# Attention phase: packed 64-column V tiles, with the two heads of a pair weighed into separate partition halves of PSUM

A Trainium2 kernel in raw Bass, reviewed for correctness before it was run.

## The reference

~~~python
import jax, jax.numpy as jnp
from jax import lax
import numpy as np
D_MODEL = 1024
BATCH = 1
SEQ = 4096
DEPTH = 2
N_A_LAYERS = DEPTH // 2
N_B_LAYERS = DEPTH - N_A_LAYERS
POOL_WINDOWS = (2, 4, 8, 16)
N_POOL_GROUPS = len(POOL_WINDOWS)
POOL_GROUP = D_MODEL // N_POOL_GROUPS
MAX_POOL = max(POOL_WINDOWS)
HEAD_DIM = 64
N_Q_HEADS = D_MODEL // HEAD_DIM
N_KV_HEADS = 4
Q_PER_KV = N_Q_HEADS // N_KV_HEADS
WINDOW = 128
BLOCK = 128
ROPE_THETA = 10000.0
N_GROUPS = 4
EXPERTS_PER_GROUP = 8
N_EXPERTS = N_GROUPS * EXPERTS_PER_GROUP
TOP_K_IN_GROUP = 2
D_EXPERT = 512
PLE_DIM = 256
EPS = 1e-6
kernel_name = 'yoco_pool_swa_sink_hier_moe_ple'
def rmsnorm(x, g):
    xf = x.astype(jnp.float32)
    y = xf * lax.rsqrt(jnp.mean(xf * xf, axis=-1, keepdims=True) + EPS)
    return (y * g.astype(jnp.float32)).astype(x.dtype)
def rope_tables(positions):
    inv = ROPE_THETA ** (-jnp.arange(0, HEAD_DIM, 2, dtype=jnp.float32) / HEAD_DIM)
    ang = positions.astype(jnp.float32)[..., None] * inv
    return jnp.cos(ang)[:, :, None, :], jnp.sin(ang)[:, :, None, :]
def apply_rope(x, cos, sin):
    xf = x.astype(jnp.float32)
    x1, x2 = jnp.split(xf, 2, axis=-1)
    out = jnp.concatenate([x1 * cos - x2 * sin, x2 * cos + x1 * sin], axis=-1)
    return out.astype(x.dtype)
def pool_mixer(hn, w_pool, scale):
    B, S, D = hn.shape
    xg = hn.reshape(B, S, N_POOL_GROUPS, POOL_GROUP).astype(jnp.float32)
    c = jnp.cumsum(xg, axis=1)
    c = jnp.pad(c, ((0, 0), (MAX_POOL, 0), (0, 0), (0, 0)))
    t = jnp.arange(S)
    means = []
    for gi, w in enumerate(POOL_WINDOWS):
        win_sum = c[:, MAX_POOL:, gi] - c[:, MAX_POOL - w:MAX_POOL - w + S, gi]
        cnt = jnp.minimum(t + 1, w).astype(jnp.float32)
        means.append(win_sum / cnt[None, :, None])
    d = (jnp.stack(means, axis=2) - xg).astype(hn.dtype)
    y = jnp.einsum('bsgc,gce->bsge', d, w_pool).reshape(B, S, D)
    return y * scale
def shared_kv(h, g_kv, w_k, w_v, cos, sin):
    B, S, _ = h.shape
    hn = rmsnorm(h, g_kv)
    k = apply_rope((hn @ w_k).reshape(B, S, N_KV_HEADS, HEAD_DIM), cos, sin)
    v = (hn @ w_v).reshape(B, S, N_KV_HEADS, HEAD_DIM)
    return k, v
def banded_blocks(t, nb):
    B = t.shape[0]
    tp = jnp.pad(t, ((0, 0), (BLOCK, 0), (0, 0), (0, 0)))
    tb = tp.reshape(B, nb + 1, BLOCK, N_KV_HEADS, HEAD_DIM)
    return jnp.concatenate([tb[:, :-1], tb[:, 1:]], axis=2)
def swa_sink_attention(hn, w_q, w_o, sinks, k, v, cos, sin):
    B, S, D = hn.shape
    nb = S // BLOCK
    q = apply_rope((hn @ w_q).reshape(B, S, N_Q_HEADS, HEAD_DIM), cos, sin)
    q = (q * (HEAD_DIM ** -0.5)).reshape(B, nb, BLOCK, N_KV_HEADS, Q_PER_KV, HEAD_DIM)
    kb = banded_blocks(k, nb)
    vb = banded_blocks(v, nb)
    s = jnp.einsum('bnqkgd,bnjkd->bnkgqj', q, kb).astype(jnp.float32)
    i = jnp.arange(BLOCK)[:, None]
    j = jnp.arange(2 * BLOCK)[None, :]
    rel = i + BLOCK - j
    band = (rel >= 0) & (rel < WINDOW)
    valid = (jnp.arange(nb)[:, None, None] > 0) | (j >= BLOCK)[None]
    mask = (band[None] & valid)[None, :, None, None]
    s = jnp.where(mask, s, -jnp.inf)
    sink = sinks.astype(jnp.float32).reshape(1, 1, N_KV_HEADS, Q_PER_KV, 1, 1)
    m = jnp.maximum(jnp.max(s, axis=-1, keepdims=True), sink)
    e = jnp.exp(s - m)
    pr = (e / (jnp.sum(e, axis=-1, keepdims=True) + jnp.exp(sink - m))).astype(vb.dtype)
    o = jnp.einsum('bnkgqj,bnjkd->bnqkgd', pr, vb).reshape(B, S, N_Q_HEADS * HEAD_DIM)
    return o @ w_o
def hierarchical_moe(hn, w_grp, b_grp, w_exp_r, b_exp_r, w_gate, w_up, w_down):
    B, S, D = hn.shape
    T = B * S
    xt = hn.reshape(T, D)
    gl = (xt @ w_grp).astype(jnp.float32) + b_grp.astype(jnp.float32)
    gp = jax.nn.softmax(gl, axis=-1)
    pg, gsel = lax.top_k(gp, 1)
    el = ((xt @ w_exp_r).astype(jnp.float32) + b_exp_r.astype(jnp.float32))
    el = el.reshape(T, N_GROUPS, EXPERTS_PER_GROUP)
    el_sel = jnp.take_along_axis(el, gsel[:, :, None], axis=1)[:, 0]
    top_logit, eidx = lax.top_k(el_sel, TOP_K_IN_GROUP)
    gates = pg * jax.nn.softmax(top_logit, axis=-1)
    expert_id = gsel * EXPERTS_PER_GROUP + eidx
    flat_e = expert_id.reshape(-1)
    flat_tok = jnp.repeat(jnp.arange(T, dtype=jnp.int32), TOP_K_IN_GROUP)
    flat_g = gates.reshape(-1)
    order = jnp.argsort(flat_e)
    stok = flat_tok[order]
    sg = flat_g[order]
    group_sizes = jnp.bincount(flat_e, length=N_EXPERTS).astype(jnp.int32)
    xs = xt[stok]
    a = jax.nn.silu(lax.ragged_dot(xs, w_gate, group_sizes)) * lax.ragged_dot(xs, w_up, group_sizes)
    y = lax.ragged_dot(a, w_down, group_sizes) * sg[:, None].astype(xs.dtype)
    out = jnp.zeros((T, D), y.dtype).at[stok].add(y)
    return out.reshape(B, S, D).astype(hn.dtype)
def per_layer_embedding(h, p_i, g_ple, w_ple_gate, w_ple_up):
    gate = jax.nn.sigmoid(rmsnorm(h, g_ple) @ w_ple_gate)
    return h + gate * (p_i @ w_ple_up)
def setup_inputs(seed: int = 0) -> dict:
    key = jax.random.key(seed)
    ks = jax.random.split(key, 32)
    f32 = jnp.float32
    def nrm(k, shape, scale):
        return jax.random.normal(k, shape, f32) * scale
    D = D_MODEL
    QD = N_Q_HEADS * HEAD_DIM
    KD = N_KV_HEADS * HEAD_DIM
    positions = (jnp.arange(SEQ, dtype=jnp.int32)[None, :]
                 + jax.random.randint(ks[2], (BATCH, 1), 0, 1024, dtype=jnp.int32))
    return {
        'x': nrm(ks[0], (BATCH, SEQ, D), 1.0),
        'p': nrm(ks[1], (DEPTH, BATCH, SEQ, PLE_DIM), 1.0),
        'positions': positions,
        'g_mix': 1.0 + nrm(ks[3], (DEPTH, D), 0.05),
        'g_ffn': 1.0 + nrm(ks[4], (DEPTH, D), 0.05),
        'pool_w': nrm(ks[5], (N_A_LAYERS, N_POOL_GROUPS, POOL_GROUP, POOL_GROUP), POOL_GROUP ** -0.5),
        'pool_scale': 1.0 + nrm(ks[6], (N_A_LAYERS, D), 0.1),
        'g_kv': 1.0 + nrm(ks[7], (D,), 0.05),
        'w_k': nrm(ks[8], (D, KD), D ** -0.5),
        'w_v': nrm(ks[9], (D, KD), D ** -0.5),
        'w_q': nrm(ks[10], (N_B_LAYERS, D, QD), D ** -0.5),
        'w_o': nrm(ks[11], (N_B_LAYERS, QD, D), QD ** -0.5),
        'sinks': nrm(ks[12], (N_B_LAYERS, N_Q_HEADS), 0.5),
        'w_group_router': nrm(ks[13], (DEPTH, D, N_GROUPS), D ** -0.5),
        'b_group_router': nrm(ks[14], (DEPTH, N_GROUPS), 0.01),
        'w_expert_router': nrm(ks[15], (DEPTH, D, N_EXPERTS), D ** -0.5),
        'b_expert_router': nrm(ks[16], (DEPTH, N_EXPERTS), 0.01),
        'w_exp_gate': nrm(ks[17], (DEPTH, N_EXPERTS, D, D_EXPERT), D ** -0.5),
        'w_exp_up': nrm(ks[18], (DEPTH, N_EXPERTS, D, D_EXPERT), D ** -0.5),
        'w_exp_down': nrm(ks[19], (DEPTH, N_EXPERTS, D_EXPERT, D), D_EXPERT ** -0.5),
        'g_ple': 1.0 + nrm(ks[20], (DEPTH, D), 0.05),
        'w_ple_gate': nrm(ks[21], (DEPTH, D, D), D ** -0.5),
        'w_ple_up': nrm(ks[22], (DEPTH, PLE_DIM, D), 0.5 * PLE_DIM ** -0.5),
        'g_final': 1.0 + nrm(ks[23], (D,), 0.05),
    }
def reference(x, p, positions, g_mix, g_ffn, pool_w, pool_scale, g_kv, w_k, w_v, w_q, w_o, sinks,
              w_group_router, b_group_router, w_expert_router, b_expert_router,
              w_exp_gate, w_exp_up, w_exp_down, g_ple, w_ple_gate, w_ple_up, g_final):
    cos, sin = rope_tables(positions)
    h = x
    k_sh = None
    v_sh = None
    for i in range(DEPTH):
        hn = rmsnorm(h, g_mix[i])
        if i < N_A_LAYERS:
            h = h + pool_mixer(hn, pool_w[i], pool_scale[i])
        else:
            jb = i - N_A_LAYERS
            h = h + swa_sink_attention(hn, w_q[jb], w_o[jb], sinks[jb], k_sh, v_sh, cos, sin)
        h = h + hierarchical_moe(rmsnorm(h, g_ffn[i]), w_group_router[i], b_group_router[i],
                                 w_expert_router[i], b_expert_router[i],
                                 w_exp_gate[i], w_exp_up[i], w_exp_down[i])
        h = per_layer_embedding(h, p[i], g_ple[i], w_ple_gate[i], w_ple_up[i])
        if i == N_A_LAYERS - 1:
            k_sh, v_sh = shared_kv(h, g_kv, w_k, w_v, cos, sin)
    return rmsnorm(h, g_final)
_drawn_inputs = setup_inputs
def setup_inputs(seed=0):
    import zlib
    import numpy as np
    out = dict(_drawn_inputs(seed))
    spreads = {}
    factors = {'g_kv': 4.008,
     'sinks': 24.594,
     'b_group_router': 3.15,
     'b_expert_router': 2.951,
     'g_ple': 5.188}
    for name, (base, spread) in spreads.items():
        noise = np.random.default_rng([zlib.crc32(name.encode()), seed]).standard_normal(out[name].shape)
        drawn = base * np.exp(spread * noise) if base else spread * noise
        out[name] = __import__('jax').numpy.asarray(drawn.astype(out[name].dtype))
    for name, factor in factors.items():
        out[name] = (out[name] * factor).astype(out[name].dtype)
    return out
~~~

## The kernel before

This version passed the check below.

Parts that the change does not touch are left out, as marked.

~~~python
from contextlib import ExitStack
import numpy as np
import concourse.bass as bass
from concourse import mybir
F32 = mybir.dt.float32
BF16 = mybir.dt.bfloat16
I32 = mybir.dt.int32
U32 = mybir.dt.uint32
ALU = mybir.AluOpType
ACT = mybir.ActivationFunctionType
AX_X = mybir.AxisListType.X
P = 128
D = 1024
T = 4096
NT = T // P
KD = D // P
WINDOWS = (2, 4, 8, 16)
POOL_GROUP = D // len(WINDOWS)
TAIL = max(WINDOWS)
HEAD = 64
NQ = 16
NKV = 4
KVW = NKV * HEAD
NGRP = 4
EPG = 8
NE = NGRP * EPG
NLOG = NGRP + NE
F = 512
KF = F // P
PLE = 256
KPLE = PLE // P
EPS = 1e-6
NEG = -1.0e30
MAX_TILES = 2 * NT + NE
WCHUNK = 2048
NCHUNK = 3 * D * F // P // WCHUNK
POOL_CHUNKS = 3
INV_FREQ = (np.float32(10000.0) ** (-np.arange(0, HEAD, 2, dtype=np.float32) / np.float32(HEAD))).astype(np.float32)
# ... lines 39 to 44 left out
class Mem:
# ... lines 46 to 48 left out
    def sb(self, name, shape, dt=F32):
        return self.stack.enter_context(self.nc.sbuf_tensor(f"{self.tag}_{name}", shape, dt))
    def ps(self, name, shape, dt=F32):
        return self.stack.enter_context(self.nc.psum_tensor(f"{self.tag}_ps_{name}", shape, dt))
    def sem(self, name):
        return self.nc.alloc_semaphore(f"{self.tag}_{name}")
    def sems(self, names):
        return [self.sem(n) for n in names.split()]
def row(vec):
    n = vec.shape[0]
    return vec.rearrange("(o n) -> o n", o=1).to_broadcast([P, n])
def mm3(pe, out, lhs_hi, lhs_lo, rhs_hi, rhs_lo, first, last):
    pe.matmul(out, lhs_hi, rhs_hi, start=first, stop=False)
    pe.matmul(out, lhs_hi, rhs_lo, start=False, stop=False)
    return pe.matmul(out, lhs_lo, rhs_hi, start=False, stop=last)
def constants_phase(nc, C):
    with ExitStack() as stack:
# ... lines 66 to 113 left out
        def _(dve):
# ... lines 115 to 123 left out
            for g, w in enumerate(WINDOWS):
                dve.scalar_tensor_tensor(out=C.band[:, g, :], in0=keep[:, g, :], scalar=1.0 / w, in1=C.ident[:],
                                         op0=ALU.mult, op1=ALU.subtract).then_inc(band_ready, 1)
                dve.tensor_tensor(band_first[:, g, :], inv_count[:, g, :], C.ident[:],
                                  ALU.subtract).then_inc(band_ready, 1)
            dve.tensor_copy(C.band_prev[:], band_prev[:])
            dve.wait_ge(band_ready, 15)
# ... lines 131 to 141 left out
def pool_phase(nc, A, C):
    RING = 4
    with ExitStack() as stack:
# ... lines 145 to 233 left out
        def _(act):
            def step(s, r):
                if has(s - 2):
                    act.wait_ge(T_done, s - 1)
                    wait(act, log_done, s - 2)
                    act.activation(hnT[:], ps_T[:], ACT.Copy).then_inc(hnT_done, 1)
                if has(s):
                    act.wait_ge(pool_done, s + 1)
                    wait(act, mix_done, s)
                    act.activation(pooled[:], ps_pool[:], ACT.Copy).then_inc(pooled_done, 1)
                if has(s - 1):
                    act.wait_ge(h1_done, s)
                    wait(act, ssh_done, s - 1)
                    act.activation(junk_h[:], h1[(r - 1) % 2][:], ACT.Square, accum_out=ssh[:]).then_inc(ssh_done, 1)
                if has(s + 1):
                    i = (r + 1) % RING
                    act.wait_ge(rsx_done, s + 2)
                    wait(act, pool_done, s - 1)
                    act.activation(xn[i][:, 0, :], x[i][:], ACT.Copy, scale=rsx[:, i:i + 1]).then_inc(xh_done, 1)
                if has(s - 1):
                    u = (r - 1) % 2
                    act.wait_ge(hn_done, s)
                    wait(act, row_stored[u], done(s - 3, u) if has(s - 3) else 0)
                    act.activation(hrow[u][:, 0:D], hn[:], ACT.Copy).then_inc(hi_done, 1)
                if has(s + 2):
                    i = (r + 2) % RING
# ... lines 260 to 264 left out
        def _(dve):
# ... lines 266 to 272 left out
            def step(s, r):
# ... lines 274 to 293 left out
                if has(s + 1):
                    i = (r + 1) % RING
                    dve.wait_ge(xh_done, s + 2)
                    dve.scalar_tensor_tensor(out=xn[i][:, 1, :], in0=x[i][:], scalar=rsx[:, i:i + 1], in1=xn[i][:, 0, :],
                                             op0=ALU.mult, op1=ALU.subtract).then_inc(xl_done, 1)
                if has(s - 1):
                    dve.wait_ge(hi_done, s)
                    dve.wait_ge(hn_done, s)
                    dve.tensor_tensor(hrow[u][:, D:2 * D], hn[:], hrow[u][:, 0:D], ALU.subtract).then_inc(lo_done, 1)
                if has(s + 2):
                    i = (r + 2) % RING
# ... lines 305 to 351 left out
def route_phase(nc, C, layer):
    with ExitStack() as stack:
# ... lines 354 to 380 left out
        B = 8
# ... lines 382 to 413 left out
        def _(dve):
# ... lines 415 to 419 left out
            L = C.logits
# ... lines 421 to 428 left out
            dve.tensor_tensor(ex[:], gl[:, :, 0:NGRP], gmax[:, :, 0:1].to_broadcast([P, NT, NGRP]),
                              ALU.subtract).then_inc(e_in, 1)
            link(dve.tensor_copy(gsel[:], gidx[:, :, 0]))
            link(dve.tensor_tensor(pen[:], C.iota[:, 0:NGRP].unsqueeze(1).to_broadcast([P, NT, NGRP]),
# ... lines 433 to 442 left out
            link(dve.memset(C.zero[:], 0.0))
            dve.tensor_tensor(ediff[:], emax[:, :, 1], emax[:, :, 0], ALU.subtract).then_inc(e_in, 1)
            for c in (0, 1):
                link(dve.tensor_copy(esel[:, c, :], eidx[:, :, c]))
# ... lines 447 to 514 left out
def experts_phase(nc, A, C, layer):
    with ExitStack() as stack:
# ... lines 517 to 552 left out
        def lo_part(eng, e, u, c, lo_done):
            eng.wait_ge(hi_done, NCHUNK * e + c + 1)
            w = slice(c * WCHUNK, (c + 1) * WCHUNK)
            eng.tensor_tensor(w_lo[u][:, w], raw[:, c, :], w_hi[u][:, w], ALU.subtract).then_inc(lo_done, 1)
        @block.sync
        def _(sp):
# ... lines 559 to 569 left out
        def _(act):
            def split(e, u):
                if not isinstance(e, int):
                    ends = act.value_load(C.ends[0:1, bass.ds(e - 1, 1)], min_val=1, max_val=MAX_TILES - 1)
                for c in range(NCHUNK):
                    act.wait_ge(raw_loaded[c], 16 * (e + 1))
                    if not isinstance(e, int):
                        act.wait_ge((gate_mm, up_mm, down_mm)[c // 2], ends * (1, 2, 2)[c // 2])
                    act.activation(w_hi[u][:, c * WCHUNK:(c + 1) * WCHUNK], raw[:, c, :], ACT.Copy).then_inc(hi_done, 1)
            def store(k, stored):
                act.wait_ge(y_done, 2 * k + 4)
# ... lines 581 to 599 left out
        def _(pool):
# ... lines 601 to 603 left out
            def gather(k):
                at = slice(k, k + 1) if isinstance(k, int) else bass.ds(k, 1)
                pool.tensor_copy(token[:], C.slot_token[:, at]).then_inc(token_done, 1)
                pool.wait_ge(token_done, k + 1)
                pool.sem_inc(token_seen, 1)
# ... lines 609 to 628 left out
        def _(dve):
# ... lines 630 to 635 left out
            def tiles(e):
                first, end = bounds(dve, e)
                with dve.Fori(first, end) as k:
                    dve.wait_ge(silu_done, k + 1)
                    for h in (0, 1):
# ... lines 641 to 644 left out
                        dve.wait_ge(a_mul, 2 * k + h + 1)
                        dve.tensor_tensor(a[:, 1, c], a32[:, c], a[:, 0, c], ALU.subtract).then_inc(a_done, 1)
                        j = slice(h * KF // 2, (h + 1) * KF // 2)
                        dve.wait_ge(aT_mm, 2 * k + h + 1)
# ... lines 649 to 666 left out
        def _(pe):
# ... lines 668 to 673 left out
            def turn_a(k, h):
# ... lines 675 to 679 left out
                mm.then_inc(aT_mm, 1)
            def into_f(ps, u, part, c, rows):
                for j in rows:
                    w = slice((part * KD + j) * F + c.start, (part * KD + j) * F + c.stop)
# ... lines 684 to 717 left out
def split_weights(nc, C, tag, gains, jobs):
    depth = 4
    with ExitStack() as stack:
# ... lines 721 to 727 left out
        def _(sp):
# ... lines 729 to 731 left out
            for n, (sources, _, hi, _) in enumerate(jobs):
                wait(sp, lo_done, n - depth + 1)
                for parts, rows in sources:
                    sp.dma_start(raw[n % depth][parts, 0:hi.shape[1]], rows).then_inc(raw_loaded[n % depth], 16)
        loads = [0] * depth
        landed = []
# ... lines 738 to 741 left out
        def _(act):
            wait(act, gain_done, len(gains))
            for n, (_, gain, hi, _) in enumerate(jobs):
                act.wait_ge(raw_loaded[n % depth], landed[n])
# ... lines 746 to 748 left out
        def _(dve):
            wait(dve, gain_loaded, 16 * len(gains))
            for _, factor, gain in gains:
                dve.tensor_scalar(gain, gain, factor, None, ALU.mult).then_inc(gain_done, 1)
            wait(dve, gain_done, len(gains))
            for n, (_, gain, hi, lo) in enumerate(jobs):
                dve.wait_ge(hi_done, n + 1)
                src = raw[n % depth][:, 0:hi.shape[1]]
                dve.scalar_tensor_tensor(out=lo, in0=src, scalar=1.0 if gain is None else gain, in1=hi,
                                         op0=ALU.mult, op1=ALU.subtract).then_inc(lo_done, 1)
def rotary_tables(nc, A, C, cos, sin):
    magic = float(1.5 * 2 ** 23)
# ... lines 761 to 806 left out
def combine_phase(nc, A, C, layer, out):
    qkv = layer == 0
    with ExitStack() as stack:
# ... lines 810 to 887 left out
        def _(sp):
            if not qkv:
                sp.dma_start(g_final[:], row(A["g_final"])).then_inc(g_loaded, 16)
            def step(s, u, load, head, mid_, tail):
# ... lines 892 to 900 left out
                if tail and qkv:
                    t = s - 1
                    sp.wait_ge(rot_add, 3 * t + 3)
                    sp.dma_start(q_t[t], q_out[:]).then_inc(q_st, 16)
                    sp.wait_ge(v_done, t + 1)
                    sp.dma_start(kv_t[t], kv_out[:]).then_inc(q_st, 16)
                if tail and not qkv:
# ... lines 908 to 919 left out
        def _(pool):
            def step(s, u, load, head, mid_, tail):
                if load:
                    t = s + 2
                    wait(pool, h2_done, t - 1)
                    at = slice(t, t + 1) if isinstance(t, int) else bass.ds(t, 1)
                    pool.tensor_copy(slot[u][:], C.slot_row[:, :, at].rearrange("p c t -> p (c t)")).then_inc(slot_done, 1)
                    pool.wait_ge(slot_done, t + 1)
                    pool.sem_inc(slot_seen, 1)
# ... lines 929 to 941 left out
        def _(act):
            def step(s, u, load, head, mid_, tail):
                v = 1 - u
                if head:
                    t = s + 1
                    act.wait_ge(p_ld[v], done(t, v))
                    wait(act, x_mm, t)
                    act.activation(ph[:, 0, :], p_in[v][:], ACT.Copy).then_inc(ph_done, 1)
                    act.wait_ge(h2_done, t + 1)
                    wait(act, ss3_done, s)
                    wait(act, ss2_done, t)
                    act.activation(junk[:], h2[v][:], ACT.Square, accum_out=ss2[:]).then_inc(ss2_done, 1)
                if head:
                    t = s + 1
                    act.wait_ge(rs2_done, t + 1)
                    act.activation(x[:, 0, :], h2[v][:], ACT.Copy, scale=rs2[:, 0:1]).then_inc(xh_done, 1)
                if mid_:
                    for h in (0, 1):
# ... lines 960 to 966 left out
                    if qkv:
                        act.wait_ge(rs3_done, s + 1)
                        wait(act, x3_mm, s)
                        act.activation(x3[:, 0, :], h3[u][:], ACT.Copy, scale=rs3[:, 0:1]).then_inc(x3h_done, 1)
            steps(act, step)
        @block.vector
        def _(dve):
            if not qkv:
                dve.wait_ge(g_loaded, 16)
            def rotate(t, at, src, dst, heads, n, mm, mm_count, pairs):
                nf = HEAD // 2
                shape = [P, heads, nf]
# ... lines 979 to 991 left out
                for half, op in ((0, ALU.subtract), (1, ALU.add)):
# ... lines 993 to 998 left out
                    last = dve.tensor_tensor(o, i0, i1, op)
                last.then_inc(rot_add, 1)
            def step(s, u, load, head, mid_, tail):
                v = 1 - u
                if head:
# ... lines 1004 to 1012 left out
                    dve.wait_ge(ph_done, t + 1)
                    dve.tensor_tensor(ph[:, 1, :], p_in[v][:], ph[:, 0, :], ALU.subtract).then_inc(pl_done, 1)
                    dve.wait_ge(ss2_done, t + 1)
                    dve.tensor_scalar(ms2[:], ss2[:], 1.0 / D, EPS, ALU.mult, ALU.add).then_inc(ms2_done, 1)
# ... lines 1017 to 1027 left out
                if head:
                    t = s + 1
                    dve.wait_ge(xh_done, t + 1)
                    dve.scalar_tensor_tensor(out=x[:, 1, :], in0=h2[v][:], scalar=rs2[:, 0:1], in1=x[:, 0, :],
                                             op0=ALU.mult, op1=ALU.subtract).then_inc(xl_done, 1)
                def take_x(t):
                    dve.wait_ge(x_mm, t + 1)
# ... lines 1035 to 1060 left out
                if mid_ and qkv:
                    dve.wait_ge(x3h_done, s + 1)
                    dve.scalar_tensor_tensor(out=x3[:, 1, :], in0=h3[u][:], scalar=rs3[:, 0:1], in1=x3[:, 0, :],
                                             op0=ALU.mult, op1=ALU.subtract).then_inc(x3l_done, 1)
                if tail and qkv:
                    t = s - 1
                    at = slice(t, t + 1) if isinstance(t, int) else bass.ds(t, 1)
                    wait(dve, q_st, 32 * t)
                    for h in (0, 1):
                        rotate(t, at, ps_q[h][:], q_out[:, 512 * h:512 * h + 512], 8, h, q_mm, 2 * t + h + 1, True)
                    rotate(t, at, ps_kv[:, 0:KVW], kv_out[:, 0:KVW], NKV, 2, kv_mm, t + 1, False)
                    dve.tensor_copy(kv_out[:, KVW:2 * KVW], ps_kv[:, KVW:2 * KVW]).then_inc(v_done, 1)
            steps(dve, step)
        @block.tensor
        def _(pe):
            def product(dst, lhs, w, kk, c):
                for k in range(kk):
                    mm = mm3(pe, dst, lhs[:, 0, k, :], lhs[:, 1, k, :], w[:, 0, k, c], w[:, 1, k, c], k == 0, k == kk - 1)
                return mm
            def step(s, u, load, head, mid_, tail):
# ... lines 1081 to 1096 left out
                def up(h):
                    c = slice(512 * h, 512 * h + 512)
                    if qkv and h == 0:
                        wait(pe, rot_mul, 3 * (s - 2) + 3)
                        wait(pe, v_done, s - 1)
                    wait(pe, mid_done, 2 * s + h - 1)
                    product(ps_up[h][:], pT[u], wu, KPLE, c).then_inc(up_mm, 1)
# ... lines 1104 to 1139 left out
                    product(ps_q[1][:], x3T, wq, KD, slice(512, 1024)).then_inc(q_mm, 1)
                    if mid_:
                        pe.wait_ge(mid_done, 2 * s + 1)
                    product(ps_kv[:], x3T, wkv, KD, slice(0, 512)).then_inc(kv_mm, 1)
            steps(pe, step)
def attention_phase(nc, A, C):
    NP = NQ // 2
    HALF = NP // 2
    with ExitStack() as stack:
        m = Mem(nc, "att", stack)
        wo = m.sb("wo", [P, 2, KD, D], BF16)
        src = A["w_o"][0].rearrange("(jj s i e) n -> jj i s e n", jj=2, s=2, i=4)
        jobs = [([(slice(0, HEAD), src[c // 4, c % 4, 0]), (slice(HEAD, P), src[c // 4, c % 4, 1])], None,
                 wo[:, 0, c, :], wo[:, 1, c, :]) for c in range(NP)]
        split_weights(nc, C, "aw", [], jobs)
        g_ffn = m.sb("g_ffn", [P, D])
        w_router = m.sb("w_router", [P, KD, NLOG])
        bias = m.sb("bias", [P, NLOG])
        sink = m.sb("sink", [P, NQ])
        q_in = [m.sb(f"q_in{u}", [P, D]) for u in (0, 1)]
        kv_in = [m.sb(f"kv_in{u}", [P, 2 * KVW]) for u in (0, 1)]
        h3 = [m.sb(f"h3_{u}", [P, D]) for u in (0, 1)]
        qT = m.sb("qT", [P, NP, P])
        kT = [m.sb(f"kT{u}", [P, 2, 2, P]) for u in (0, 1)]
        vp = [m.sb(f"v{u}", [P, 2, NKV, P], BF16) for u in (0, 1)]
        W = 2 * P
        score = [m.sb(f"score{c}", [P, 2, W + 1]) for c in range(NP)]
        ER = 4
        ex = [m.sb(f"ex{i}", [P, 2, W + 1]) for i in range(ER)]
        pr = [m.sb(f"pr{i}", [P, 2, 2, W], BF16) for i in (0, 1)]
        prT = [m.sb(f"prT{jj}", [P, 8, HALF, P], BF16) for jj in (0, 1)]
        mx, nmx, esum, rden = (m.sb(n, [P, NQ]) for n in ("mx", "nmx", "esum", "rden"))
        oT = m.sb("oT", [P, 2, KD, P], BF16)
        h4 = [m.sb(f"h4_{u}", [P, D]) for u in (0, 1)]
        hn = m.sb("hn", [P, D])
        hnT = m.sb("hnT", [P, KD, P])
        hrow = [m.sb(f"hrow{u}", [P, 2 * D], BF16) for u in (0, 1)]
        junk = m.sb("junk", [P, D])
        ss, ms, rs = (m.sb(n, [P, 1]) for n in ("ss", "ms", "rs"))
        ps_s = m.ps("s", [P, 2, 2, W])
        ps_p = m.ps("p", [P, 2, 8, P], BF16)
        ps_o = m.ps("o", [P, 2, 512])
        ps_x = m.ps("x", [P, D])
        ps_log, ps_k = ps_o[:, 0, 0:NLOG], ps_o[:, 1, 0:2 * P].rearrange("p (j n) -> p j n", j=2)
        loaded, fixed = m.sems("loaded fixed")
        q_ld, kv_ld, h3_ld, h4_st, row_st = ([m.sem(f"{n}{u}") for u in (0, 1)] for n in ("q_ld", "kv_ld", "h3_ld", "h4_st", "row_st"))
        turn_mm, qT_done, kT_done, vh_done, v_done = m.sems("turn_mm qT_done kT_done vh_done v_done")
        s_mm, top_open, mx_done, nmx_done, e_done, rden_done, ph_done, pl_done, pT_mm, pT_done = m.sems(
            "s_mm top_open mx_done nmx_done e_done rden_done ph_done pl_done pT_mm pT_done")
# ... lines 1189 to 1211 left out
        def _(sp):
            with nc.allow_non_contiguous_dma(reason="sinks in head-pair order, once"):
                for jj in (0, 1):
                    for k in (0, 1):
                        sp.dma_start(sink[:, 8 * jj + k:8 * jj + 8:2],
                                     row(A["sinks"][0][8 * jj + 4 * k:8 * jj + 4 * k + 4])).then_inc(loaded, 16)
            sp.dma_start(q_in[0][:], q_t[0]).then_inc(q_ld[0], 16)
            sp.dma_start(kv_in[0][:], kv_t[0]).then_inc(kv_ld[0], 16)
            sp.dma_start(g_ffn[:], row(A["g_ffn"][1])).then_inc(loaded, 16)
            load_router(nc, sp, A, w_router, bias, 1, loaded)
            def step(s, u, load, nxt, cur, prev, prev2):
                v = 1 - u
                if load:
                    wait(sp, turn_mm, s + 1)
                    sp.dma_start(q_in[u][:], q_t[s + 2]).then_inc(q_ld[u], 16)
                if cur:
                    wait(sp, h4_done, 2 * (s - 1))
                    sp.dma_start(h3[u][:], h3_t[s]).then_inc(h3_ld[u], 16)
                if prev2:
                    sp.wait_ge(lo_done, s - 1)
                    sp.dma_start(row_t[s - 2], hrow[u][:]).then_inc(row_st[u], 16)
                if load:
                    wait(sp, v_done, s + 1)
                    sp.dma_start(kv_in[u][:], kv_t[s + 2]).then_inc(kv_ld[u], 16)
                if prev:
                    sp.wait_ge(h4_done, 2 * s)
                    sp.dma_start(h4_t[s - 1], h4[v][:]).then_inc(h4_st[v], 16)
            steps(sp, step)
            for u in (0, 1):
                sp.wait_ge(h4_st[u], 8 * NT)
                sp.wait_ge(row_st[u], 8 * NT)
        @block.gpsimd
        def _(pool):
            for u in (0, 1):
                pool.memset(kT[u][:], 0.0).then_inc(fixed, 1)
                pool.memset(vp[u][:], 0.0).then_inc(fixed, 1)
            def heads(t, c):
                pool.wait_ge(rden_done, pairs(t, c))
                wait(pool, pT_mm, pairs(t, c - 2))
                pool.tensor_tensor(pr[c % 2][:, 0, :, :], ex[c % ER][:, :, 0:W],
                                   rden[:, 2 * c:2 * c + 2].unsqueeze(2).to_broadcast([P, 2, W]), ALU.mult).then_inc(ph_done, 1)
            def step(s, u, load, nxt, cur, prev, prev2):
                for c in range(NP):
                    if c == 7 and prev:
                        pool.wait_ge(ms_done, s)
                        wait(pool, hn_done, s - 1)
                        pool.tensor_tensor(rs[:], ms[:], C.minus_half[:], ALU.pow).then_inc(rs_done, 1)
                    if c < NP - 1 and cur:
                        heads(s, c + 1)
                    if c == NP - 1 and nxt:
                        heads(s + 1, 0)
            steps(pool, step)
        @block.scalar
        def _(act):
            def exps(t, c):
                act.wait_ge(nmx_done, pairs(t, c))
                wait(act, pl_done, pairs(t, c - ER))
                for k in (0, 1):
                    n = 2 * c + k
                    e = act.activation(ex[c % ER][:, k, :], score[c][:, k, :], ACT.Exp, bias=nmx[:, n:n + 1],
                                       accum_out=esum[:, n:n + 1])
                e.then_inc(e_done, 1)
            def out_hi(t, jj):
                act.wait_ge(pv_mm, 2 * t + jj + 1)
                wait(act, wo_mm, 2 * t)
                act.activation(oT[:, 0, HALF * jj:HALF * jj + HALF, :], ps_o[:, jj, :].rearrange("p (i n) -> p i n", i=HALF),
                               ACT.Copy).then_inc(oh_done, 1)
            def step(s, u, load, nxt, cur, prev, prev2):
                v = 1 - u
                for c in range(NP):
                    if c == 0 and prev2:
                        act.wait_ge(hn_done, s - 1)
                        wait(act, row_st[u], done(s - 4, u) if not isinstance(s, int) or s >= 4 else 0)
                        act.activation(hrow[u][:, 0:D], hn[:], ACT.Copy).then_inc(hi_done, 1)
                    if c == 1 and prev2:
                        act.wait_ge(hnT_mm, s - 1)
                        wait(act, log_mm, s - 2)
                        act.activation(hnT[:], ps_x[:], ACT.Copy).then_inc(hnT_done, 1)
                    if c == 1 and prev:
                        out_hi(s - 1, 1)
                    if c == 1 and cur:
                        act.wait_ge(kv_ld[u], done(s, u))
                        wait(act, pv_mm, 2 * s)
                        act.wait_ge(fixed, 4)
                        vin = kv_in[u][:, KVW:2 * KVW].rearrange("p (j k e) -> p j k e", k=2, e=HEAD)
                        for k in (0, 1):
                            last = act.activation(vp[u][:, 0, k:NKV:2, k * HEAD:k * HEAD + HEAD], vin[:, :, k, :], ACT.Copy)
                        last.then_inc(vh_done, 1)
                    if c == 6 and prev:
                        act.wait_ge(h4_done, 2 * s)
                        wait(act, ss_done, s - 1)
                        act.activation(junk[:], h4[v][:], ACT.Square, accum_out=ss[:]).then_inc(ss_done, 1)
                    if c == 6 and nxt:
                        act.wait_ge(turn_mm, s + 2)
                        wait(act, s_mm, NP * (s + 1))
                        act.activation(qT[:], ps_x[:], ACT.Copy).then_inc(qT_done, 1)
                    if c == 7 and cur:
                        out_hi(s, 0)
                    if c < NP - 2 and cur:
                        exps(s, c + 2)
                    if c >= NP - 2 and nxt:
                        exps(s + 1, c + 2 - NP)
            steps(act, step)
        @block.vector
        def _(dve):
            dve.wait_ge(loaded, 16 * 9)
            for c in range(NP):
                dve.tensor_copy(score[c][:, :, W:W + 1], sink[:, 2 * c:2 * c + 2].unsqueeze(2)).then_inc(top_open, 1)
            def top(t, c):
                dve.wait_ge(s_mm, pairs(t, c))
                wait(dve, e_done, pairs(t - 1, c))
                dve.sem_inc(top_open, 1)
                mask = C.mask_first if isinstance(t, int) and t == 0 else C.mask
                for k in (0, 1):
                    n = 2 * c + k
                    last = dve.tensor_tensor_reduce(out=score[c][:, k, 0:W], in0=ps_s[:, c % 2, k, :], in1=mask[:],
                                                    scale=1.0, scalar=sink[:, n:n + 1], op0=ALU.add, op1=ALU.max,
                                                    accum_out=mx[:, n:n + 1])
                last.then_inc(mx_done, 1)
                dve.wait_ge(mx_done, pairs(t, c))
                dve.tensor_scalar(nmx[:, 2 * c:2 * c + 2], mx[:, 2 * c:2 * c + 2], -1.0, None, ALU.mult).then_inc(nmx_done, 1)
# ... lines 1333 to 1335 left out
            def rests(t, c):
                dve.wait_ge(ph_done, pairs(t, c))
                for k in (0, 1):
                    n = 2 * c + k
                    last = dve.scalar_tensor_tensor(out=pr[c % 2][:, 1, k, :], in0=ex[c % ER][:, k, 0:W], scalar=rden[:, n:n + 1],
                                                    in1=pr[c % 2][:, 0, k, :], op0=ALU.mult, op1=ALU.subtract)
                last.then_inc(pl_done, 1)
            def turned(t, c):
                jj, i = divmod(c, HALF)
                dve.wait_ge(pT_mm, pairs(t, c))
                if i == 0:
                    wait(dve, pv_mm, 2 * (t - 1) + jj + 1)
                dve.tensor_copy(prT[jj][:, :, i, :], ps_p[:, c % 2, :, :]).then_inc(pT_done, 1)
            def out_lo(t, jj):
                dve.wait_ge(oh_done, 2 * t + jj + 1)
                h = slice(HALF * jj, HALF * jj + HALF)
                dve.tensor_tensor(oT[:, 1, h, :], ps_o[:, jj, :].rearrange("p (i n) -> p i n", i=HALF), oT[:, 0, h, :],
                                  ALU.subtract).then_inc(ol_done, 1)
            def residual(t, par, n):
                c = slice(512 * n, 512 * n + 512)
                dve.wait_ge(wo_mm, 2 * t + n + 1)
                dve.wait_ge(h3_ld[par], done(t, par))
                if n == 0:
                    wait(dve, h4_st[par], done(t - 2, par) if not isinstance(t, int) or t >= 2 else 0)
                dve.tensor_tensor(h4[par][:, c], ps_x[:, c], h3[par][:, c], ALU.add).then_inc(h4_done, 1)
            def step(s, u, load, nxt, cur, prev, prev2):
                v = 1 - u
                for c in range(NP):
                    if c > 0 and cur:
                        turned(s, c - 1)
                    if c == 1 and prev:
                        out_lo(s - 1, 1)
                    if cur:
                        rests(s, c)
                    if c < NP - 1 and cur:
                        over(s, c + 1)
                    if c == 2 and cur:
                        dve.wait_ge(vh_done, s + 1)
                        vin = kv_in[u][:, KVW:2 * KVW].rearrange("p (j k e) -> p j k e", k=2, e=HEAD)
                        for k in (0, 1):
                            at = (slice(k, NKV, 2), slice(k * HEAD, k * HEAD + HEAD))
                            last = dve.tensor_tensor(vp[u][:, 1, at[0], at[1]], vin[:, :, k, :], vp[u][:, 0, at[0], at[1]],
                                                     ALU.subtract)
                        last.then_inc(v_done, 1)
                    if c in (4, 5) and prev:
                        residual(s - 1, v, c - 4)
                    if c == 6 and prev2:
                        dve.wait_ge(log_mm, s - 1)
                        at = slice(s - 2, s - 1) if isinstance(s, int) else bass.ds(s - 2, 1)
                        dve.tensor_tensor(C.logits[:, at, :].rearrange("p a b -> p (a b)"), ps_log, bias[:],
                                          ALU.add).then_inc(log_done, 1)
                    if c == 6 and nxt:
                        dve.wait_ge(turn_mm, s + 2)
                        wait(dve, s_mm, NP * (s + 1))
                        dve.wait_ge(fixed, 4)
                        for k in (0, 1):
                            rows = slice(HEAD * k, HEAD * k + HEAD)
                            last = dve.tensor_copy(kT[v][rows, :, k, :], ps_k[rows, :, :])
                        last.then_inc(kT_done, 1)
                    if c == 6 and prev:
                        dve.wait_ge(ss_done, s)
                        dve.tensor_scalar(ms[:], ss[:], 1.0 / D, EPS, ALU.mult, ALU.add).then_inc(ms_done, 1)
                    if c < NP - 2 and cur:
                        top(s, c + 2)
                    if c == 7 and nxt:
                        top(s + 1, 0)
                    if c == 7 and cur:
                        turned(s, 7)
                    if c == 7 and nxt:
                        top(s + 1, 1)
                        over(s + 1, 0)
                    if c == 0 and prev2:
                        dve.wait_ge(hi_done, s - 1)
                        dve.wait_ge(hn_done, s - 1)
                        dve.tensor_tensor(hrow[u][:, D:2 * D], hn[:], hrow[u][:, 0:D], ALU.subtract).then_inc(lo_done, 1)
                    if c == 7 and cur:
                        out_lo(s, 0)
                    if c == 7 and prev:
                        dve.wait_ge(rs_done, s)
# ... lines 1415 to 1419 left out
        def _(pe):
            pe.wait_ge(loaded, 16 * 9)
            def scores(t, par, c):
                if c < 2:
                    pe.wait_ge(qT_done, t + 1)
                    pe.wait_ge(kT_done, t + 1)
                wait(pe, mx_done, pairs(t, c - 2))
                jj = c // HALF
                for b, keys in ((0, kT[1 - par]), (1, kT[par])):
                    mm = pe.matmul(ps_s[:, c % 2, :, b * P:(b + 1) * P], qT[:, c, :], keys[:, jj, :, :],
                                   start=True, stop=True)
                mm.then_inc(s_mm, 1)
            def turn(t, c):
                pe.wait_ge(pl_done, pairs(t, c))
                wait(pe, pT_done, pairs(t, c - 2))
                for part in (0, 1):
                    for k in (0, 1):
                        for b in (0, 1):
                            mm = pe.transpose(ps_p[:, c % 2, 4 * part + 2 * k + b, :], pr[c % 2][:, part, k, b * P:(b + 1) * P],
                                              C.ident_bf[:])
                mm.then_inc(pT_mm, 1)
            def weigh(t, par, jj):
                pe.wait_ge(pT_done, pairs(t, HALF * jj + HALF - 1))
                pe.wait_ge(v_done, t + 1)
                wait(pe, ol_done, 2 * (t - 1) + jj + 1)
                out = ps_o[:, jj, :].rearrange("p (i n) -> p i n", i=HALF)
                n = 0
                for k in (0, 1):
                    for b, val in ((0, vp[1 - par]), (1, vp[par])):
                        hi, lo = (prT[jj][:, 4 * part + 2 * k + b, :, :] for part in (0, 1))
                        v_hi, v_lo = (val[:, part, 2 * jj + k, :] for part in (0, 1))
                        mm = mm3(pe, out, v_hi, v_lo, hi, lo, n == 0, n == 3)
                        n += 1
                mm.then_inc(pv_mm, 1)
            def project(n, jj):
                c = slice(512 * n, 512 * n + 512)
                for k in range(HALF * jj, HALF * jj + HALF):
                    mm = mm3(pe, ps_x[:, c], oT[:, 0, k, :], oT[:, 1, k, :], wo[:, 0, k, c], wo[:, 1, k, c],
                             k == 0, k == KD - 1)
                return mm
            def step(s, u, load, nxt, cur, prev, prev2):
                v = 1 - u
                for c in range(NP):
                    if c == 6 and nxt:
                        t = s + 1
                        pe.wait_ge(q_ld[v], done(t, v))
                        pe.wait_ge(kv_ld[v], done(t, v))
                        wait(pe, h4_done, 2 * s)
                        wait(pe, ol_done, 2 * s)
                        for k in range(KD):
                            pe.transpose(ps_x[:, k * P:(k + 1) * P], q_in[v][:, k * P:(k + 1) * P], C.ident[:])
                        for j in (0, 1):
                            mm = pe.transpose(ps_k[:, j, :], kv_in[v][:, j * P:(j + 1) * P], C.ident[:])
                        mm.then_inc(turn_mm, 1)
                    if c < NP - 2 and cur:
                        scores(s, u, c + 2)
                    if c == 0 and prev:
# ... lines 1477 to 1513 left out
class Shared:
    def __init__(self, nc, stack):
# ... lines 1516 to 1523 left out
        self.zero = m.sb("zero", [P, 1])
        self.band = m.sb("band", [P, len(WINDOWS), P], BF16)
        self.band_first = m.sb("band_first", [P, 2, len(WINDOWS), P], BF16)
        self.band_prev = m.sb("band_prev", [P, len(WINDOWS), TAIL], BF16)
        self.mask = m.sb("mask", [P, 2 * P])
        self.mask_first = m.sb("mask_first", [P, 2 * P])
# ... lines 1530 to 1534 left out
        dram = lambda name, shape, dt=F32: nc.dram_tensor(name, shape, dt, kind="Internal").ap()
# ... lines 1536 to 1539 left out
        self.q_rows = dram("q_rows", [T, D])
        self.kv_rows = dram("kv_rows", [T, 2 * KVW])
def build(nc, A, out, phases=None):
    with ExitStack() as stack:
        C = Shared(nc, stack)
        todo = [lambda: constants_phase(nc, C), lambda: pool_phase(nc, A, C), lambda: route_phase(nc, C, 0),
                lambda: experts_phase(nc, A, C, 0), lambda: combine_phase(nc, A, C, 0, out),
                lambda: attention_phase(nc, A, C), lambda: route_phase(nc, C, 1),
                lambda: experts_phase(nc, A, C, 1), lambda: combine_phase(nc, A, C, 1, out)]
        for n, phase in enumerate(todo):
            if phases is None or n in phases:
                phase()
_INS = ['x', 'p', 'positions', 'g_mix', 'g_ffn', 'pool_w', 'pool_scale', 'g_kv', 'w_k', 'w_v', 'w_q', 'w_o', 'sinks',
        'w_group_router', 'b_group_router', 'w_expert_router', 'b_expert_router',
        'w_exp_gate', 'w_exp_up', 'w_exp_down', 'g_ple', 'w_ple_gate', 'w_ple_up', 'g_final']
def kernel(**inputs):
# ... lines 1556 to 1559 left out
    for name in _INS:
        arrays[f"in_{name}"] = a = np.ascontiguousarray(inputs[name])
        A[name] = nc.dram_tensor(f"in_{name}", a.shape, mybir.dt.from_np(a.dtype), kind="ExternalInput").ap()
    out = nc.dram_tensor("out", [1, T, D], F32, kind="ExternalOutput").ap()
# ... lines 1564 to 1567 left out
~~~

## The change

The V buffers `vp` used to hold each KV head in a 128-column slot padded with zeros, so that both heads of a pair could accumulate into one 128-partition output. The change stores V densely as `[P, 2, NKV, HEAD]` and sends each head's product straight to its own 64 partitions of `ps_o`. Each matmul then loads 64 weight columns instead of 128, the padding memsets go away, and the V split takes one ScalarE and one VectorE instruction per tile. The three hi/lo products are interleaved over the two heads so that neighbouring matmuls use different column halves of the array.

~~~diff
--- before.py
+++ after.py
@@ -1160,9 +1160,9 @@
         kv_in = [m.sb(f"kv_in{u}", [P, 2 * KVW]) for u in (0, 1)]
         h3 = [m.sb(f"h3_{u}", [P, D]) for u in (0, 1)]
         qT = m.sb("qT", [P, NP, P])
         kT = [m.sb(f"kT{u}", [P, 2, 2, P]) for u in (0, 1)]
-        vp = [m.sb(f"v{u}", [P, 2, NKV, P], BF16) for u in (0, 1)]
+        vp = [m.sb(f"v{u}", [P, 2, NKV, HEAD], BF16) for u in (0, 1)]
         W = 2 * P
         score = [m.sb(f"score{c}", [P, 2, W + 1]) for c in range(NP)]
         ER = 4
         ex = [m.sb(f"ex{i}", [P, 2, W + 1]) for i in range(ER)]
@@ -1243,9 +1243,8 @@
         @block.gpsimd
         def _(pool):
             for u in (0, 1):
                 pool.memset(kT[u][:], 0.0).then_inc(fixed, 1)
-                pool.memset(vp[u][:], 0.0).then_inc(fixed, 1)
             def heads(t, c):
                 pool.wait_ge(rden_done, pairs(t, c))
                 wait(pool, pT_mm, pairs(t, c - 2))
                 pool.tensor_tensor(pr[c % 2][:, 0, :, :], ex[c % ER][:, :, 0:W],
@@ -1291,13 +1290,11 @@
                         out_hi(s - 1, 1)
                     if c == 1 and cur:
                         act.wait_ge(kv_ld[u], done(s, u))
                         wait(act, pv_mm, 2 * s)
-                        act.wait_ge(fixed, 4)
-                        vin = kv_in[u][:, KVW:2 * KVW].rearrange("p (j k e) -> p j k e", k=2, e=HEAD)
-                        for k in (0, 1):
-                            last = act.activation(vp[u][:, 0, k:NKV:2, k * HEAD:k * HEAD + HEAD], vin[:, :, k, :], ACT.Copy)
-                        last.then_inc(vh_done, 1)
+                        act.wait_ge(fixed, 2)
+                        vin = kv_in[u][:, KVW:2 * KVW].rearrange("p (j e) -> p j e", e=HEAD)
+                        act.activation(vp[u][:, 0, :, :], vin, ACT.Copy).then_inc(vh_done, 1)
                     if c == 6 and prev:
                         act.wait_ge(h4_done, 2 * s)
                         wait(act, ss_done, s - 1)
                         act.activation(junk[:], h4[v][:], ACT.Square, accum_out=ss[:]).then_inc(ss_done, 1)
@@ -1370,14 +1367,10 @@
                     if c < NP - 1 and cur:
                         over(s, c + 1)
                     if c == 2 and cur:
                         dve.wait_ge(vh_done, s + 1)
-                        vin = kv_in[u][:, KVW:2 * KVW].rearrange("p (j k e) -> p j k e", k=2, e=HEAD)
-                        for k in (0, 1):
-                            at = (slice(k, NKV, 2), slice(k * HEAD, k * HEAD + HEAD))
-                            last = dve.tensor_tensor(vp[u][:, 1, at[0], at[1]], vin[:, :, k, :], vp[u][:, 0, at[0], at[1]],
-                                                     ALU.subtract)
-                        last.then_inc(v_done, 1)
+                        vin = kv_in[u][:, KVW:2 * KVW].rearrange("p (j e) -> p j e", e=HEAD)
+                        dve.tensor_tensor(vp[u][:, 1, :, :], vin, vp[u][:, 0, :, :], ALU.subtract).then_inc(v_done, 1)
                     if c in (4, 5) and prev:
                         residual(s - 1, v, c - 4)
                     if c == 6 and prev2:
                         dve.wait_ge(log_mm, s - 1)
@@ -1386,9 +1379,9 @@
                                           ALU.add).then_inc(log_done, 1)
                     if c == 6 and nxt:
                         dve.wait_ge(turn_mm, s + 2)
                         wait(dve, s_mm, NP * (s + 1))
-                        dve.wait_ge(fixed, 4)
+                        dve.wait_ge(fixed, 2)
                         for k in (0, 1):
                             rows = slice(HEAD * k, HEAD * k + HEAD)
                             last = dve.tensor_copy(kT[v][rows, :, k, :], ps_k[rows, :, :])
                         last.then_inc(kT_done, 1)
@@ -1441,16 +1434,15 @@
             def weigh(t, par, jj):
                 pe.wait_ge(pT_done, pairs(t, HALF * jj + HALF - 1))
                 pe.wait_ge(v_done, t + 1)
                 wait(pe, ol_done, 2 * (t - 1) + jj + 1)
-                out = ps_o[:, jj, :].rearrange("p (i n) -> p i n", i=HALF)
-                n = 0
-                for k in (0, 1):
-                    for b, val in ((0, vp[1 - par]), (1, vp[par])):
-                        hi, lo = (prT[jj][:, 4 * part + 2 * k + b, :, :] for part in (0, 1))
-                        v_hi, v_lo = (val[:, part, 2 * jj + k, :] for part in (0, 1))
-                        mm = mm3(pe, out, v_hi, v_lo, hi, lo, n == 0, n == 3)
-                        n += 1
+                products = [(b, val, v_part, p_part) for b, val in ((0, vp[1 - par]), (1, vp[par]))
+                            for v_part, p_part in ((0, 0), (0, 1), (1, 0))]
+                for n, (b, val, v_part, p_part) in enumerate(products):
+                    for k in (0, 1):
+                        out = ps_o[HEAD * k:HEAD * k + HEAD, jj, :].rearrange("p (i n) -> p i n", i=HALF)
+                        mm = pe.matmul(out, val[:, v_part, 2 * jj + k, :], prT[jj][:, 4 * p_part + 2 * k + b, :, :],
+                                       start=n == 0, stop=n == len(products) - 1)
                 mm.then_inc(pv_mm, 1)
             def project(n, jj):
                 c = slice(512 * n, 512 * n + 512)
                 for k in range(HALF * jj, HALF * jj + HALF):
~~~

## The check

The check is the build for the chip, then a run in the instruction-level simulator with its race detector on. The run must end, and the outputs must be finite and agree with the reference within bounds. The ways it can end:

A. it passes
B. a data race: two accesses to the same memory (SBUF, PSUM or DRAM) that nothing orders, a PSUM bank conflict among them
C. a semaphore race: a wait that different increments can meet, or an increment or clear that is not ordered with a wait and can change what the wait sees
D. deadlock or hang: instructions wait on each other for ever, whether the build finds the cycle, the simulator stops, or the run times out
E. NaN or inf turns up in an output or on the way
F. wrong values: finite, but they differ from the reference by more than the check allows
G. a read of memory that was never written or still holds another tile's data, or an access out of bounds
H. the build refuses the kernel: no space, an operand or instruction that the hardware rules do not allow, or a check of the builder such as low-precision accumulation
I. the chip stops the program with an error

## The review, before the run

**V indexing.** The old write put head `2*j+k` at `k:NKV:2`. The new `"p (j e) -> p j e"` view gives the same index directly, and `weigh` still reads `2 * jj + k`. Shapes agree: `vp[u][:, 0, :, :]` and `vin` are both [128, 4, 64]. Safe.

**Products.** The (v_part, p_part) pairs (0,0), (0,1), (1,0) are the three that `mm3` issued. Over two blocks that is six per head, with start at n==0 and stop at n==5. The moving operand index `4 * p_part + 2 * k + b` matches what `turn` stores. Safe.

**PSUM bits.** Two groups are open at once in bank jj, on partitions 0-63 and 64-127. These are quadrants 0-1 and 2-3. The Trainium skill's PSUM page says a start clears the bank only on the quadrants it writes, so neither group clears the other. The output starts at partition 0 or 64 with M=64, which are legal column tiles. `oT` keeps its layout. The builder must derive the column tile from the output's start partition, which is a small risk.

**Semaphores.**
- `fixed` now gets two increments, from the `kT` memsets, and both visible waits drop to 2.
- `vh_done` and `v_done` still rise once per tile.
- `pv_mm` still rises once per `weigh`, on the last matmul. PE completes matmuls in order, so that covers the k=0 half as well.

**Reuse of vp[u].** ScalarE waits for `pv_mm` to reach 2*s before writing at step s. That covers both halves of tile s-1, the last reader of `vp[u]`. VectorE follows through `vh_done`. `kv_in` is released by `v_done`, as before. Safe.

**First tile, the place that deserves the least trust.** For t=0 and par=0, `weigh` takes `(0, vp[1 - par])`, which is `vp[1]`. No branch drops b=0 on the first tile.
- The writers of `vp[1]` are the ScalarE copy and the VectorE subtract in step s=1. ScalarE's copy waits for `pv_mm` to reach 2, so it cannot run until tile 0 has been weighed.
- Before the change, `pool.memset(vp[u][:], 0.0)` supplied this content. It served the padding and also the missing block before the sequence. The change deletes it.
- PE's `v_done` wait for t=0 needs only 1, which says that `vp[0]` is ready and nothing about `vp[1]`.
- The keys still have this protection: `pool.memset(kT[u][:], 0.0)` remains, so tile 0's scores against `kT[1]` are defined.

`C.mask_first` should drive the probabilities for b=0 to exactly 0, but that does not remove the read. PE still loads `vp[1][:, 0, 2*jj+k, :]` and `vp[1][:, 1, 2*jj+k, :]` as stationary operands, for both jj. Never-written bytes are NaN in the simulator, and 0 × NaN is NaN.

The tensors come from a stack that earlier phases also used. The address therefore probably carries bytes of an earlier phase's weights or activations, which the simulator refuses to read under a new tensor. Only an unchecked stale read that happened to hold finite bf16 patterns would be harmless, because finite values times zero add nothing.

The failure should therefore be the read itself, at the first `weigh(0, 0, 0)`. If it is not reported there, NaN in the first 128 tokens is next most likely. A memset of `vp[1]` ordered before tile 0's `weigh`, or skipping b=0 when t is 0, would close it.

**Numerics.** The order of the six products per head does not change.

Chances: A 9%, B 2%, C 1%, D 2%, E 25%, F 2%, G 54%, H 4%, I 1%.

Forecast: G

## The result

The version read memory that it had not written, or went out of bounds.

~~~text
RuntimeError: Attempt to read data for sbuf tensor att_v1 (id: 180) accessed memory that's potentially conflicting with
  - cb0_wq (line 50, 
~~~

## The repair

A later version passed the same check. Against the failing version:

~~~diff
--- before.py
+++ after.py
@@ -1238,18 +1238,19 @@
                     sp.dma_start(h4_t[s - 1], h4[v][:]).then_inc(h4_st[v], 16)
             steps(sp, step)
             for u in (0, 1):
                 sp.wait_ge(h4_st[u], 8 * NT)
                 sp.wait_ge(row_st[u], 8 * NT)
         @block.gpsimd
         def _(pool):
             for u in (0, 1):
                 pool.memset(kT[u][:], 0.0).then_inc(fixed, 1)
+                pool.memset(vp[u][:], 0.0).then_inc(fixed, 1)
             def heads(t, c):
                 pool.wait_ge(rden_done, pairs(t, c))
                 wait(pool, pT_mm, pairs(t, c - 2))
                 pool.tensor_tensor(pr[c % 2][:, 0, :, :], ex[c % ER][:, :, 0:W],
                                    rden[:, 2 * c:2 * c + 2].unsqueeze(2).to_broadcast([P, 2, W]), ALU.mult).then_inc(ph_done, 1)
             def step(s, u, load, nxt, cur, prev, prev2):
                 for c in range(NP):
                     if c == 7 and prev:
                         pool.wait_ge(ms_done, s)
@@ -1285,19 +1286,19 @@
                     if c == 1 and prev2:
                         act.wait_ge(hnT_mm, s - 1)
                         wait(act, log_mm, s - 2)
                         act.activation(hnT[:], ps_x[:], ACT.Copy).then_inc(hnT_done, 1)
                     if c == 1 and prev:
                         out_hi(s - 1, 1)
                     if c == 1 and cur:
                         act.wait_ge(kv_ld[u], done(s, u))
                         wait(act, pv_mm, 2 * s)
-                        act.wait_ge(fixed, 2)
+                        act.wait_ge(fixed, 4)
                         vin = kv_in[u][:, KVW:2 * KVW].rearrange("p (j e) -> p j e", e=HEAD)
                         act.activation(vp[u][:, 0, :, :], vin, ACT.Copy).then_inc(vh_done, 1)
                     if c == 6 and prev:
                         act.wait_ge(h4_done, 2 * s)
                         wait(act, ss_done, s - 1)
                         act.activation(junk[:], h4[v][:], ACT.Square, accum_out=ss[:]).then_inc(ss_done, 1)
                     if c == 6 and nxt:
                         act.wait_ge(turn_mm, s + 2)
                         wait(act, s_mm, NP * (s + 1))
@@ -1374,19 +1375,19 @@
                         residual(s - 1, v, c - 4)
                     if c == 6 and prev2:
                         dve.wait_ge(log_mm, s - 1)
                         at = slice(s - 2, s - 1) if isinstance(s, int) else bass.ds(s - 2, 1)
                         dve.tensor_tensor(C.logits[:, at, :].rearrange("p a b -> p (a b)"), ps_log, bias[:],
                                           ALU.add).then_inc(log_done, 1)
                     if c == 6 and nxt:
                         dve.wait_ge(turn_mm, s + 2)
                         wait(dve, s_mm, NP * (s + 1))
-                        dve.wait_ge(fixed, 2)
+                        dve.wait_ge(fixed, 4)
                         for k in (0, 1):
                             rows = slice(HEAD * k, HEAD * k + HEAD)
                             last = dve.tensor_copy(kT[v][rows, :, k, :], ps_k[rows, :, :])
                         last.then_inc(kT_done, 1)
                     if c == 6 and prev:
                         dve.wait_ge(ss_done, s)
                         dve.tensor_scalar(ms[:], ss[:], 1.0 / D, EPS, ALU.mult, ALU.add).then_inc(ms_done, 1)
                     if c < NP - 2 and cur:
                         top(s, c + 2)
~~~

## Which parts matter

Each of these was run through the same check:

- only the part of the repair at lines 1247 to 1247 (from `def heads(t, c):`) of the failing version: failed with a data race ("RaceCondition: Single-core race (core 0) / READ(att_kT1) without proper synchronization with prior op WRITE(att_kT1) which is Pool instruction #522, but this READ is only synchronized with Pool instructions through #521. / Prior Instruction I-6194 :  PL Memset out=[dt.float32@att_kT1_set:[[512, 128], [1, 512]]] mode=Const constant=0  update:S[att_fixed]++1")
- only the part of the repair at lines 1294 to 1294 (from `act.wait_ge(fixed, 2)`) of the failing version: deadlocked ("DeadlockException: Deadlock detected! / simulate(): machine quiescent with 12 timeline(s) still parked — deadlock: /   core 0 I-6079: parked on SemWait { wait: SyncWait { sync_type: semaphore, id: 116, ant_name: Some("att_v_done"), wait_mode: sem_ge_imm, wait_value: Some(1), wait_reg: None }, receive_overhead_ns: 0 }")
- only the part of the repair at lines 1383 to 1383 (from `dve.wait_ge(fixed, 2)`) of the failing version: deadlocked ("DeadlockException: Deadlock detected! / simulate(): machine quiescent with 29 timeline(s) still parked — deadlock: /   core 0 I-6079: parked on SemWait { wait: SyncWait { sync_type: semaphore, id: 116, ant_name: Some("att_v_done"), wait_mode: sem_ge_imm, wait_value: Some(1), wait_reg: None }, receive_overhead_ns: 0 }")
- the repair without its part at lines 1247 to 1247 (from `def heads(t, c):`) of the failing version: deadlocked ("DeadlockException: Deadlock detected! / simulate(): machine quiescent with 29 timeline(s) still parked — deadlock: /   core 0 I-6079: parked on SemWait { wait: SyncWait { sync_type: semaphore, id: 116, ant_name: Some("att_v_done"), wait_mode: sem_ge_imm, wait_value: Some(1), wait_reg: None }, receive_overhead_ns: 0 }")
- the repair without its part at lines 1294 to 1294 (from `act.wait_ge(fixed, 2)`) of the failing version: passed the check
- the repair without its part at lines 1383 to 1383 (from `dve.wait_ge(fixed, 2)`) of the failing version: failed with a data race ("RaceCondition: Single-core race (core 0) / READ(att_kT1) without proper synchronization with prior op WRITE(att_kT1) which is Pool instruction #522, but this READ is only synchronized with Pool instructions through #521. / Prior Instruction I-6194 :  PL Memset out=[dt.float32@att_kT1_set:[[512, 128], [1, 512]]] mode=Const constant=0  update:S[att_fixed]++1")

## Why

**The fault.** The change deletes `pool.memset(vp[u][:], 0.0).then_inc(fixed, 1)`. That line zeroed the padding of the old 128-wide slots. It also gave `vp[1]` its contents for tile 0, which has no previous block.

`weigh` builds its products from `((0, vp[1 - par]), (1, vp[par]))` with no exception for the first tile. At t=0, par=0, the b=0 operand is `vp[1]`. The first product, with k=0, loads `vp[1][:, 0, 2 * jj, :]` as weights.

The remaining visible writers of `vp[1]` first run for tile 1. ScalarE's copy there stands behind `wait(act, pv_mm, 2 * s)`, which is 2 at s=1, so tile 0 must be weighed first. PE's `pe.wait_ge(v_done, t + 1)` at t=0 needs 1, which vouches only for `vp[0]`.

The read of `att_v1` therefore meets bytes never written under that tensor. Those bytes still belong to `cb0_wq`, a tensor whose address was reused, and the simulator refuses the read. The message names no reader. VectorE also reads `vp[u][:, 0, :, :]`, but only after ScalarE has written the same bytes, so PE is the only visible candidate.

**What cures it.** Two of the three edits are needed together: the memset at 1247 and the VectorE wait at 1383.

- The restored memset stands between the two `kT` memsets, so the increments run `kT[0]`, `vp[0]`, `kT[1]`, `vp[1]`. A wait for 2 now ends after `vp[0]`. The memset alone gives exactly that race: the read of `att_kT1` is ordered through Pool #521, while the write is #522. The reader in code is `scores`, through `kT_done`.
- Raising only ScalarE's wait with the memset leaves the same race, because `scores` goes by VectorE's `kT_done`.
- The memset with only VectorE's wait at 4 passes. `kT_done` then implies all four memsets. PE's scores for tile 0, and the `weigh` that depends on them, come after it.

The higher count in ScalarE's wait at 1294 is not needed for the check. Its write of `vp[0]` needs increment 2, and its write of `vp[1]` follows `pv_mm`.

This is a real cure: tile 0's missing block is again defined as zero. The dense layout, the head indexing and the separate partition halves of `ps_o` stay in the passing version, so they are not at fault.

**The deadlocks.** Without the memset the visible code gives `fixed` two increments, and a wait for 4 never ends.

- ScalarE's wait stands before `vh_done`. VectorE must pass `vh_done` before it raises `v_done`.
- VectorE's own wait stands in the `nxt` part for tile 0, before the `cur` part that raises `v_done`.

Either way `v_done` stays 0. The parked wait for 1 fits SP's `wait(sp, v_done, s + 1)` at s=0. With VectorE blocked, PE would stop earlier, at `kT_done`. The engine of I-6079 is not shown.

**Not settled.** Zeroing only `vp[1]`, or skipping b=0 on tile 0, is not run. By the code `vp[0]` is fully written before use, so its memset now matters only for the counts.

## On a chip

Possibly not: the chip would multiply leftover bytes of `cb0_wq` by probabilities that `C.mask_first` should make zero, and finite leftovers then add nothing. Leftovers that read as NaN or inf in bf16 would spoil the first 128 tokens. This rests on the code alone; the building of the mask and the dtype of `cb0_wq` are not visible, and no chip run is shown.

## The review in hindsight

The review found the fault and chose the right letter. The deciding step was to list the writers of `vp[1]` and place them against tile 0: "ScalarE's copy waits for `pv_mm` to reach 2, so it cannot run until tile 0 has been weighed." It then saw that the deleted memset "served the padding and also the missing block before the sequence", and that the keys kept theirs. It also expected an earlier phase's bytes at that address, as the message confirms with `cb0_wq`.

The proposed cure, "A memset of `vp[1]` ordered before tile 0's `weigh`", rightly asks for an order but does not say how to get it, and so does not mention the shared count on `fixed`. With the memset put back between the `kT` memsets and the waits left at 2, the run fails with a race on `att_kT1`. The order of the increments in the loop over `u` would have shown it.

## What to carry to other kernels

When a repacked buffer no longer needs padding, list every read that the old memset fed before deleting it, above all the first trip of a double buffer that reads the "previous" slot. A probability masked to zero does not excuse the read: the simulator refuses bytes that still belong to another tensor. When several memsets raise one semaphore, recount which writes each wait value covers after any is added or removed. Here the memset without the higher count raced, and the higher count without the memset deadlocked.
